# A change to a kernel

A Trainium2 kernel in Tile. Each change is traced through the code before it is run; then its result is given, and at the end why.

## The inputs

From the reference program:

~~~python
D_MODEL = 2048
BATCH = 1
SEQ = 128
DEPTH = 1
DEC_BATCH = 1
DEC_SEQ = 256
PAST_LEN = 128
GRID_W = 64
CHUNK = 128
EPS = 1e-6
M_HEADS = 4
M_DK = 256
M_DV = 256
M_WIDTH = M_HEADS * M_DV
R_HEADS = 8
R_DK = 128
R_DV = 128
R_WIDTH = R_HEADS * R_DV
ROPE_BASE = 10000.0
ROPE_FREQS = R_DK // 4
S_HEADS = 16
S_P = 64
S_GROUPS = 2
S_N = 128
S_WIDTH = S_HEADS * S_P
CONV_W = 4
CONV_CH = S_WIDTH + 2 * S_GROUPS * S_N
D_FF = 4 * D_MODEL
N_BRANCH = 3
IN_SIZES = (M_HEADS * M_DK, M_HEADS * M_DK, M_WIDTH, M_WIDTH, 2 * M_HEADS, 2 * M_HEADS,
            R_HEADS * R_DK, R_HEADS * R_DK, R_WIDTH, R_WIDTH,
            S_WIDTH, CONV_CH, 2 * S_HEADS,
            N_BRANCH * D_MODEL)
IN_COLS = sum(IN_SIZES)
kernel_name = "hybrid_mlstm_retnet_ssd_diffusion_step"
_first_inputs = setup_inputs
_narrow_inputs = setup_inputs
~~~

The reference program's inputs, by name, type and shape:

~~~text
x_prompt: float32 [1, 128, 2048]
x_sample: float32 [1, 256, 2048]
c: float32 [1, 2048]
state_mlstm_C: float32 [1, 1, 2, 4, 256, 256]
state_mlstm_n: float32 [1, 1, 2, 4, 256]
state_mlstm_m: float32 [1, 1, 2, 4]
state_ret: float32 [1, 1, 2, 8, 128, 128]
state_ssd: float32 [1, 1, 2, 16, 64, 128]
c_ctx: float32 [2048]
w_mod: float32 [1, 2048, 12288]
b_mod: float32 [1, 12288]
norm_mix_g: float32 [1, 2048]
norm_mlp_g: float32 [1, 2048]
w_in: float32 [1, 2048, 16944]
m_igate_b: float32 [1, 2, 4]
m_fgate_b: float32 [1, 2, 4]
m_norm_g: float32 [1, 1024]
r_decay: float32 [1, 2, 8]
r_norm_g: float32 [1, 1024]
s_conv_w: float32 [1, 4, 1536]
s_conv_b: float32 [1, 1536]
s_dt_bias: float32 [1, 2, 16]
s_a_log: float32 [1, 2, 16]
s_d: float32 [1, 16]
s_norm_g: float32 [1, 1024]
w_br_m: float32 [1, 1024, 2048]
w_br_r: float32 [1, 1024, 2048]
w_br_s: float32 [1, 1024, 2048]
w_out: float32 [1, 2048, 2048]
w_ff1: float32 [1, 2048, 8192]
w_ff2: float32 [1, 8192, 2048]
final_norm_g: float32 [2048]
~~~

## The kernel

This version passes the check below. Parts that the changes do not touch are left out, as marked.

~~~python
from collections import deque
from contextlib import ExitStack
import concourse.bass as bass
import concourse.tile as tile
from concourse import mybir
from concourse._compat import with_exitstack
F32 = mybir.dt.float32
F32R = mybir.dt.float32r
AF = mybir.ActivationFunctionType
ALU = mybir.AluOpType
PSUM = bass.MemoryType.PSUM
DRAM = bass.MemoryType.DRAM
D = 2048
T = 384
KT = D // 128
DFF = 8192
EPS = 1e-6
MQ, MK, MV, MO, MI = 0, 1024, 2048, 3072, 4096
RQ, RK, RV, RG = 4112, 5136, 6160, 7184
SZ, SX, SDT, GL = 8208, 9232, 10768, 10800
GRP = ((0, 0, 128), (1, 128, 384))
CW = {}
CWID = 0
for _n, _s in (("ident", 128), ("wkp", 2), ("sel2", 2), ("mm", 1), ("dm", 1), ("dmm", 1), ("sgn", 1), ("eps", 2),
               ("triU", 128), ("triL", 128), ("bigF", 128), ("bigB", 128), ("ones", 128),
               ("relF", 128), ("relB", 128), ("pqF", 128), ("pqB", 128),
               ("cosq", 128), ("sinq", 128), ("cosk", 128), ("sink", 128)):
    CW[_n] = (CWID, _s)
    CWID += _s
CW0, CW1 = CW["triU"][0], CW["relF"][0]
class Block:
    def __init__(self, kind, operand, evac, kt, post=None, pre=None, sync=False):
        self.kind, self.operand, self.evac, self.kt = kind, operand, evac, kt
        self.post, self.pre, self.sync, self.ps, self.pops = post, pre, sync, None, 0
        self.work, self.hold = [], 0
@with_exitstack
def hybrid_step(ctx: ExitStack, tc: tile.TileContext, cpack, x_prompt, x_sample, c, state_mlstm_C,
                state_mlstm_n, state_mlstm_m, state_ret, state_ssd, c_ctx, w_mod, b_mod, norm_mix_g,
                norm_mlp_g, w_in, m_igate_b, m_fgate_b, m_norm_g, r_decay, r_norm_g, s_conv_w, s_conv_b,
                s_dt_bias, s_a_log, s_d, s_norm_g, w_br_m, w_br_r, w_br_s, w_out, w_ff1, w_ff2,
                final_norm_g, y_prompt, y_sample, new_C, new_n, new_m, new_ret, new_ssd):
    nc = tc.nc
    act, dve, pool, pe, sp = nc.scalar, nc.vector, nc.gpsimd, nc.tensor, nc.sync
    RAWB, SPB = 6, 3
    class Pool:
        def __init__(self, name, side="left", space=None):
            self.st = ExitStack()
            kw = {"space": space} if space is not None else {"side": side, "reuse_waits": "tile"}
            self.p = self.st.enter_context(tc.tile_pool(name=name, bufs=1, **kw))
        def __call__(self, shape, name, bufs=1, tag=None, dt=F32):
            return self.p.tile(shape, dt, name=name, tag=tag or name, bufs=bufs)
        def close(self):
            self.st.close()
    psum = Pool("psum", space=PSUM)
    dram = Pool("dram", space=DRAM)
    cst = Pool("cst")
    strm = Pool("strm")
    hp = Pool("hp")
    P = {}
    def bank(name="sb"):
        return psum([128, 512], name, bufs=4, tag="s")
    def gbank(name="gb"):
        return psum([128, 512], name, bufs=4, tag="g")
    def raw_tile():
        return strm([128, 1024], "raw", bufs=RAWB)
    def r3(ap, a):
        return ap.rearrange("p (a b) -> p a b", a=a)
    def rnd(out, in_, **kw):
        act.activation(out=out, in_=in_, func=AF.Copy, **kw)
    def tt(eng, out, a, b, op):
        eng.tensor_tensor(out=out, in0=a, in1=b, op=op)
    def bcast(ap, axis, n):
        u = ap.unsqueeze(axis)
        s = list(u.shape)
        s[axis] = n
        return u.to_broadcast(s)
    def mm(out, l, r, start=True, stop=True):
        pe.matmul(out, l, r, start=start, stop=stop)
    def tp(out, in_):
        n = in_.shape[0]
        pe.transpose(out, in_, ident[0:n, 0:n])
    raw_list, unit_list = [], []
    raws, splits, done = {}, {}, set()
    pos = {"raw": 0, "split": 0, "used": 0}
    pend_evac, bg, delayed = [], deque(), []
    tune = {"bg": 1, "rate": 0.0, "due": 0.0, "pops": 3, "mx": 0}
    mods = deque()
    def strip(w, c0, kt, operand, evac, kind="A", row0=0, post=None, pre=None, sync=False, hold=0):
        uk, ncol = (2, 512) if kind == "B5" else (4, 256)
        blk = Block(kind, operand, evac, kt, post, pre, sync)
        blk.pops, blk.hold = tune["pops"], hold
        for k0 in range(0, kt, uk):
            a = row0 + k0 * 128
            raw_list.append((w[a:a + uk * 128, c0:c0 + ncol].rearrange("(k p) f -> p k f", p=128), uk))
            unit_list.append((blk, len(raw_list) - 1, k0, uk))
            tune["due"] += tune["rate"]
            if mods and tune["due"] >= 1:
                m = mods.popleft() + (tune["mx"],)
                tune["due"] -= 3 if m[2] == 7 else 1
                raw_list.append((mod_src(*m[:3]), 2))
                unit_list.append((Block("M", m, None, KT), len(raw_list) - 1, 0, 1))
    def raw_done(i):
        done.add(i)
        while pos["used"] in done:
            done.discard(pos["used"])
            pos["used"] += 1
    def emit_raws():
        while pos["raw"] < min(len(raw_list), pos["used"] + RAWB):
            src, nk = raw_list[pos["raw"]]
            t = raw_tile()
            sp.dma_start(out=r3(t, nk), in_=src)
            raws[pos["raw"]] = t
            pos["raw"] += 1
    def emit_splits(n):
        while pos["split"] < min(n, len(unit_list)):
            i = pos["split"]
            blk, ri, k0, uk = unit_list[i]
            emit_raws()
            while ri not in raws:
                pop_mods(1)
                emit_raws()
            if blk.kind != "M":
                s = raws.pop(ri)
                hi = strm([128, 1024], "whi", bufs=SPB, dt=F32R)
                lo = strm([128, 1024], "wlo", bufs=SPB, dt=F32R)
                rnd(hi, s)
                tt(dve, lo, s, hi.bitcast(F32), ALU.subtract)
                splits[i] = (r3(hi, uk), r3(lo, uk))
                raw_done(ri)
            pos["split"] += 1
    def flush_evac():
        for b in pend_evac:
            b.evac(b.ps)
            b.ps = None
            if b.post:
                b.post()
        pend_evac.clear()
    def later(n, fn):
        delayed.append([n, fn])
    def run_delayed(everything=False):
        cur = delayed[:]
        delayed.clear()
        for e in cur:
            e[0] -= 1
            if e[0] <= 0 or everything:
                e[1]()
            else:
                delayed.append(e)
    def bg_steps(n):
        while n and bg:
            try:
                next(bg[0])
                n -= 1
            except StopIteration:
                bg.popleft()
    def drain():
        while bg:
            bg_steps(1)
    def products(blk):
        n = blk.kt - 1
        if blk.kind == "A":
            for k, wh, wl in blk.work:
                ah, al = blk.operand(k)
                for cc in range(2):
                    o, q = blk.ps[cc][:, 0:T], slice(128 * cc, 128 * cc + 128)
                    mm(o, wh[:, q], ah, k == 0, False)
                    mm(o, wh[:, q], al, False, False)
                    mm(o, wl[:, q], ah, False, k == n)
        elif blk.kind == "B2":
            for k, wh, wl in blk.work:
                ah, al = blk.operand(k)
                for t in range(3):
                    o, q = blk.ps[t // 2][:, 256 * (t % 2):256 * (t % 2) + 256], slice(128 * t, 128 * t + 128)
                    mm(o, ah[:, q], wh, k == 0 and t == 2, False)
                    mm(o, ah[:, q], wl, False, False)
                    mm(o, al[:, q], wh, False, k == n and t > 0)
        else:
            for t in range(3):
                o, q = blk.ps[t], slice(128 * t, 128 * t + 128)
                for k, wh, wl in blk.work:
                    ah, al = blk.operand(k)
                    mm(o, ah[:, q], wh, k == 0, False)
                    mm(o, ah[:, q], wl, False, False)
                    mm(o, al[:, q], wh, False, k == n)
    def run_units():
        for i, (blk, ri, k0, uk) in enumerate(unit_list):
            if k0 == 0 and blk.sync:
                flush_evac()
            emit_splits(i + SPB)
            emit_raws()
            run_delayed()
            if k0 == 0 and blk.pre:
                blk.pre()
            if blk.kind == "M":
                mod_tile(*blk.operand, raws.pop(ri), ri)
                continue
            wh, wl = splits.pop(i)
            end = k0 + uk == blk.kt
            if k0 == 0:
                blk.ps = [gbank(), gbank()] + ([bank()] if blk.kind == "B5" else [])
                if blk.kind == "B2":
                    mm(blk.ps[0], zcol, zero, True, False)
            blk.work.extend((k0 + kk, wh[:, kk], wl[:, kk]) for kk in range(uk))
            if end or not blk.hold or k0 + blk.hold * uk < blk.kt:
                products(blk)
                blk.work = []
            bg_steps(tune["bg"])
            pop_mods(blk.pops)
            flush_evac()
            if end:
                pend_evac.append(blk)
        flush_evac()
    cp = cst([128, CW1], "cp")
    def K(n):
        o, s = CW[n]
        return cp[:, o:o + s] if o < CW1 else P["cr"][:, o - CW1:o - CW1 + s]
    ident, ones = K("ident"), K("ones")
    start = Pool("start", "right")
    xt = start([128, 3, D], "xt")
    xsrc = [x_prompt[0], x_sample[0, 0:128], x_sample[0, 128:256]]
    crow = start([32, 128], "crow")
    vr1 = start([64, 128], "vr1")
    def rows(v):
        return v.rearrange("(a b) -> a b", b=128)
    sp.dma_start(out=crow[0:16], in_=rows(c_ctx))
    sp.dma_start(out=crow[16:32], in_=rows(c[0]))
    sp.dma_start(out=cp[:, 0:CW0], in_=cpack[:, 0:CW0])
    for i in range(3):
        sp.dma_start(out=xt[:, i], in_=xsrc[i])
    for o, v in ((0, norm_mix_g[0]), (16, norm_mlp_g[0]), (32, b_mod[0, 0:D]), (48, b_mod[0, D:2 * D])):
        sp.dma_start(out=vr1[o:o + 16], in_=rows(v))
    biasv = cst([128, 1], "biasv")
    alog = cst([64, 1], "alog")
    m0 = cst([64, 1], "m0")
# ... lines 235 to 239 left out
    def colv(v):
        return v.rearrange("(a b) -> a b", b=1)
    later_loads = deque()
    def load_later(dst, src):
        later_loads.append(lambda: sp.dma_start(out=dst, in_=src))
    cs = cst([128, KT, 32], "cs")
    pool.memset(cs, 0.0)
    zero = cs[0:1].bitcast(mybir.dt.bfloat16)[:, :, 32:64]
    zcol = cs[0:1].bitcast(mybir.dt.bfloat16).rearrange("p k (m e) -> p (k m) e", e=8)[:, :, 4]
    pt = bank()
    tp(pt[:, 0:32], crow)
    for v in range(2):
        act.activation(out=cs[:, :, v], in_=pt[:, 16 * v:16 * v + 16], func=AF.Silu)
    pt = bank()
    tp(pt[:, 0:64], vr1)
    vec = cst([128, 164], "vec")
    dve.tensor_copy(out=vec[:, 0:64], in_=pt[:, 0:64])
# ... lines 257 to 262 left out
    def take_vectors(vr2, vr3):
        p = bank()
        tp(p[:, 0:84], vr2)
        tp(p[:, 84:100], vr3)
        dve.tensor_copy(out=vec[:, 64:164], in_=p[:, 0:100])
    scr_mod = dram([2, 2, D], "scr_mod")
    macc = cst([128, 2, 512], "macc")
    dq, half = deque(), []
    waiting, ready = [], set()
    def mod_src(m, q, r):
        o = m * D + 512 * q
        return w_mod[0, 256 * r:256 * r + 256, o:o + 512].rearrange("(k p) f -> p k f", p=128)
    def mod_init(m, q):
        o = m * D + 512 * q
        for v in range(2):
            sp.dma_start(out=macc[0:1, v], in_=b_mod[0:1, o:o + 512])
    def mod_begin():
        if quarters:
            m, q = quarters.popleft()
            dq.extendleft((None, None, lambda: mod_init(m, q), None, lambda: pool.memset(macc, 0.0), None, None))
    def mod_tile(m, q, r, mx, t, ri):
        t = r3(t, 2)
        def first():
            for v, kk in ((0, 0), (0, 1), (1, 0), (1, 1))[:2 + mx]:
                dve.scalar_tensor_tensor(out=macc[:, v], in0=t[:, kk], scalar=cs[:, 2 * r + kk, v:v + 1], in1=macc[:, v],
                                         op0=ALU.mult, op1=ALU.add)
            if mx < 2:
                half.append(second)
            else:
                raw_done(ri)
        def second():
            for kk in range(mx, 2):
                act.activation(out=t[:, kk], in_=t[:, kk], func=AF.Copy, scale=cs[:, 2 * r + kk, 1:2])
                tt(pool, macc[:, 1], macc[:, 1], t[:, kk], ALU.add)
            raw_done(ri)
# ... lines 298 to 300 left out
    def mod_end(m, q):
        p = bank()
        if m in (3, 4):
            for j in range(4):
                for v in range(2):
                    mm(p[:, 2 * j + v:2 * j + v + 1], macc[:, v, 128 * j:128 * j + 128], ones[:, 0:1])
            kk = slice(4 * q, 4 * q + 4)
            pv = r3(p[:, 0:8], 4)
            if m == 3:
                dve.tensor_copy(out=shF[:, kk], in_=pv)
            else:
                dve.scalar_tensor_tensor(out=scF[:, kk], in0=pv, scalar=1.0, in1=bcast(gmlp[:, kk], 2, 2),
                                         op0=ALU.add, op1=ALU.mult)
        else:
            for v in range(2):
                mm(p[32 * v:32 * v + 32], ones[:, 0:32], macc[:, v])
            row = macc[0:64, 0]
            act.copy(out=row, in_=p[0:64])
# ... lines 319 to 324 left out
    def gf_load(q):
        if "gf" not in P:
            waiting.append(q)
            return
        ready.add(q)
        for v in range(2):
            sp.dma_start(out=P["gf"][:, v, 512 * q:512 * q + 512],
                         in_=scr_mod[1, v, 512 * q:512 * q + 512].partition_broadcast(128))
    def pop_mods(n):
        while half:
            half.pop()()
        while n and dq:
            f = dq.popleft()
            if f is None:
                break
            f()
            n -= 1
# ... lines 342 to 347 left out
    for i in range(3):
        act.activation(out=junk[:, D * i:D * i + D], in_=xt[:, i], func=AF.Square, accum_out=ss[:, i:i + 1])
    act.activation(out=rst, in_=ss, func=AF.Sqrt, scale=1.0 / D, bias=K("eps")[:, 0:1])
    dve.reciprocal(out=rst, in_=rst)
    scA, shA, scF, shF = (cst([128, KT, 2], n) for n in ("scA", "shA", "scF", "shF"))
    hhi = hp([128, KT, T], "hhi", dt=F32R)
    hlo = hp([128, KT, T], "hlo", dt=F32R)
    groups = [(k, 1) for k in range(4)] + [(k, 2) for k in range(4, KT, 2)]
    NG = len(groups)
    todo, mraw, wraw, wsp, mps = deque(), {}, {}, {}, {}
    held = {"m": 0, "w": 0}
    units = [(g, u) for g in range(NG) for u in range(2 * groups[g][1])]
    for g, (k0, n) in enumerate(groups):
        seq = [("m", (g, m, hf), w_mod[0, 1024 * hf:1024 * hf + D // n, m * D + 128 * k0:m * D + 128 * k0 + 128 * n], KT // n)
               for m in (1, 0) for hf in range(n)]
        ws = [("w", (g, u), w_in[0, 128 * k0:128 * k0 + 128 * n, GL + D + 1024 // n * u:GL + D + 1024 // n * u + 1024 // n], n)
              for u in range(2 * n)]
        todo.extend(seq + ws if n == 1 else seq[0:2] + ws[0:2] + seq[2:4] + ws[2:4])
    def st_pump():
        while todo and held[todo[0][0]] < (4 if todo[0][0] == "m" else RAWB):
            kind, key, src, nk = todo.popleft()
            held[kind] += 1
            t = start([128, 2048], "mraw", bufs=4) if kind == "m" else raw_tile()
            sp.dma_start(out=r3(t, nk), in_=src.rearrange("(k p) f -> p k f", p=128))
            (mraw if kind == "m" else wraw)[key] = r3(t, nk)
    def st_scale(g):
        k0, n = groups[g]
        xi = xt[:, :, 128 * k0:128 * k0 + 128 * n]
        tt(pool, xi, xi, bcast(rst, 2, 128 * n), ALU.mult)
    def st_gemv(g, m):
# ... lines 378 to 383 left out
        for hf in range(n):
            t = mraw.pop((g, m, hf))
            nk = KT // n
            for kk in range(nk):
# ... lines 388 to 391 left out
        if m == 0:
            p = mps.pop(g)
            mps[g] = macc[:, g % 2, 0:256 * n]
            act.copy(out=mps[g], in_=p[:, 0:256 * n])
# ... lines 396 to 398 left out
    def st_vec(g):
        if g >= NG:
            return
        k0, n = groups[g]
        r = mps.pop(g)
        p = bank()
        for j in range(2 * n):
            mm(p[:, 2 * j:2 * j + 2], r[:, 128 * j:128 * j + 128], K("sel2"))
        kk = slice(k0, k0 + n)
        tt(dve, scA[:, kk], r3(p[:, 0:2 * n], n), bcast(b_sc[:, kk], 2, 2), ALU.add)
        tt(dve, scA[:, kk], scA[:, kk], bcast(gmix[:, kk], 2, 2), ALU.mult)
        tt(dve, shA[:, kk], r3(p[:, 2 * n:4 * n], n), bcast(b_sh[:, kk], 2, 2), ALU.add)
    def st_build(g):
        if g >= NG:
            return
        k0, n = groups[g]
        for k in range(k0, k0 + n):
            p = bank()
            for c_ in range(3):
                tp(p[:, 128 * c_:128 * c_ + 128], xt[:, c_, 128 * k:128 * k + 128])
            t = start([128, T], "ht", bufs=2)
            for v, a, b in GRP:
                if k % 2 or n == 1:
                    act.activation(out=t[:, a:b], in_=p[:, a:b], func=AF.Identity, scale=scA[:, k, v:v + 1],
                                   bias=shA[:, k, v:v + 1])
                else:
                    dve.tensor_scalar(out=t[:, a:b], in0=p[:, a:b], scalar1=scA[:, k, v:v + 1],
# ... lines 426 to 428 left out
    def st_split(i, eng=dve):
# ... lines 430 to 433 left out
        w = 1024 // n
        s_ = wraw.pop((g, u))
        hi = strm([128, n, w], "whi", bufs=SPB, dt=F32R)
        lo = strm([128, n, w], "wlo", bufs=SPB, dt=F32R)
        rnd(hi, s_)
        tt(eng, lo, s_, hi.bitcast(F32), ALU.subtract)
# ... lines 440 to 442 left out
    def st_half(i, half):
        g, u = units[i]
        k0, n = groups[g]
        if half:
            st_split(i + 2)
        wh, wl = wsp[i]
        nc_ = 8 // n
        for c_ in range(nc_ // 2 * half, nc_ // 2 * half + nc_ // 2):
            p = gbank()[:, 0:T]
            q = slice(128 * c_, 128 * c_ + 128)
            for kk in range(n):
                k = k0 + kk
                mm(p, wh[:, kk, q], hhi[:, k], kk == 0, False)
                mm(p, wh[:, kk, q], hlo[:, k], False, False)
                mm(p, wl[:, kk, q], hhi[:, k], False, kk == n - 1)
            a = acc[:, nc_ * u + c_]
            if g == 0:
                act.copy(out=a, in_=p)
            elif n == 1 and c_ % 2:
                t = start([128, T], "at", bufs=2)
                act.copy(out=t, in_=p)
# ... lines 464 to 469 left out
    def g_prep(hf):
        gh = strm([128, 8, 128], "gh", bufs=SPB, dt=F32R, tag="whi")
        gl_ = strm([128, 8, 128], "gl_", bufs=SPB, dt=F32R, tag="wlo")
        pool.memset(gh.bitcast(F32), 0.0)
        pool.memset(gl_.bitcast(F32), 0.0)
# ... lines 475 to 490 left out
    def st_m1(g):
        st_gemv(g, 1)
    def st_m0(g):
        st_gemv(g, 0)
    nxt = {1: {0: (st_m1, st_m0), 1: (st_vec, st_build)}, 2: {1: (st_m1,), 3: (st_m0,), 4: (st_vec,), 5: (st_build,)}}
    i = 0
    for g, (k0, n) in enumerate(groups):
        if g == 4:
            vr2, vr3 = start([84, 128], "vr2", tag="vr1"), start([16, 128], "vr3", tag="crow")
# ... lines 500 to 516 left out
        for h_ in range(4 * n):
            if g == NG - 1 and h_ in (4, 6):
                g_prep(h_ // 2 - 2)
            st_half(i + h_ // 2, h_ % 2)
# ... lines 521 to 525 left out
    def h_op(k):
        return hhi[:, k], hlo[:, k]
    gps = gbank()
    for k in range(KT):
        gh, gl_ = gates_w[k // 8]
        mm(gps[:, 0:T], gh[:, k % 8], hhi[:, k], k == 0, False)
        mm(gps[:, 0:T], gh[:, k % 8], hlo[:, k], False, False)
        mm(gps[:, 0:T], gl_[:, k % 8], hhi[:, k], False, k == KT - 1)
    for r_ in range(2):
# ... lines 535 to 548 left out
    def gates():
# ... lines 550 to 561 left out
        dve.reciprocal(out=p, in_=p)
# ... lines 563 to 595 left out
        CS = zp[0:64]
# ... lines 597 to 627 left out
        TT, E = M, u[0:64]
# ... lines 629 to 674 left out
    def m_evac_q(h):
        def f(ps):
            t = Pm([128, 2, T], "qT", bufs=2)
            for i in range(2):
                act.copy(out=t[:, i], in_=ps[i][:, 0:T])
            heads[h] = {"q": t}
        return f
    def m_evac_k(h):
        def f(ps):
            t = Pm([128, 2, T], "kT", bufs=2)
            for i in range(2):
                dve.tensor_scalar(out=t[:, i], in0=ps[i][:, 0:T], scalar1=0.0625, scalar2=None, op0=ALU.mult)
            heads[h]["k"] = t
        return f
    def m_evac_v(h):
        def f(ps):
            t = Pm([128, 3, 258], "v1", bufs=2)
            pool.memset(t[:, :, 256:258], 1.0)
            act.copy(out=t[:, 0:2, 0:256], in_=r3(ps[0], 2))
            dve.tensor_copy(out=t[:, 2, 0:256], in_=ps[1][:, 0:256])
            heads[h]["v"] = t
            bg.append(m_scan(h))
        return f
    def m_scan(h):
        H = heads.pop(h)
# ... lines 700 to 724 left out
        for d in range(2):
            W = Pm([128, T], "W", bufs=2)
# ... lines 727 to 766 left out
        for c_ in range(3):
            q = slice(128 * c_, 128 * c_ + 128)
            ps_ = []
            for d in range(2):
# ... lines 771 to 773 left out
                if c_:
                    S = C0 if c_ == 1 + d else C1
# ... lines 776 to 793 left out
        dve.reciprocal(out=sq[:, 0:3], in_=sq[:, 0:3])
# ... lines 795 to 804 left out
    def m_evac_o(h):
        def f(ps):
            if h == 3:
                drain()
            for i in range(2):
                sg = Pm([128, T], "sg", bufs=2)
                act.activation(out=sg, in_=ps[i][:, 0:T], func=AF.Sigmoid)
                tt(pool, y_m[:, 2 * h + i], y_m[:, 2 * h + i], sg, ALU.mult)
        return f
# ... lines 814 to 816 left out
    W = w_in[0]
    bg.append(gates())
    for h in range(4):
        tune.update(rate=0.65 if h else 0.0, pops=2)
# ... lines 821 to 840 left out
    SS = {}
    def s_begin():
        SS["xc"] = {}
        SS["bc"] = P["s"]([128, 4, T], "bc")
# ... lines 845 to 863 left out
            def finish():
                for i, (xp, ac) in enumerate(acs):
                    ct = 2 * j + i
                    if ct < 8 and ct % 4 == 0:
                        SS["xc"][ct // 4] = Ps([128, 4, T], "xc")
                    o = SS["xc"][ct // 4][:, ct % 4] if ct < 8 else SS["bc"][:, ct - 8]
                    act.activation(out=o[:, 0:128], in_=ac[:, 0:128], func=AF.Silu)
                    act.activation(out=o[:, 128:384], in_=ac[:, 131:387], func=AF.Silu)
                if j in (1, 3):
                    bg.append(s_scan(j // 2))
            later(1, finish)
        return f
    def s_scan(g):
        Ps, bc, y_s = P["s"], SS["bc"], P["y_s"]
        xc = SS["xc"]
        BT, CT = bc[:, g], bc[:, 2 + g]
# ... lines 880 to 882 left out
        def load(n):
            if n < 6:
                c_, d = cd[n]
                t = Cbs[n] = Ps([128, 8, 128], "Cb", bufs=5)
                r0 = 32 * d + 16 + 8 * g
                sp.dma_start(out=t, in_=scr[2, r0:r0 + 8, 128 * c_:128 * c_ + 128].partition_broadcast(128))
        def decay(n):
            c_, d = cd[n]
            t, r0 = Cbs[n], 32 * d + 16 + 8 * g
            for j in range(8):
                a = colA[:, c_, r0 + j:r0 + j + 1]
                if j < 4:
                    act.activation(out=t[:, j], in_=t[:, j], func=AF.Relu, scale=-1.0, bias=a)
                else:
                    dve.tensor_scalar(out=t[:, j], in0=t[:, j], scalar1=a, scalar2=0.0, op0=ALU.subtract, op1=ALU.min)
            act.activation(out=t[:, 0:4], in_=t[:, 0:4], func=AF.Exp, scale=-1.0)
            act.activation(out=t[:, 4:8], in_=t[:, 4:8], func=AF.Exp)
        def weigh(n):
            c_, d = cd[n]
            t = Cbs[n]
            tt(dve, t, t, bcast(cbm[:, d, 128 * c_:128 * c_ + 128], 1, 8), ALU.mult)
            xd = xds[n] = Ps([128, 512], "xd", bufs=4, tag="t2")
            tt(pool, r3(xd, 8), r3(xtok[:, c_], 8), bcast(colC[:, c_, hd[d]], 2, 64), ALU.mult)
        def pipe(n):
            if n < 6:
                decay(n)
            if 1 <= n <= 6:
                weigh(n - 1)
            if n >= 3 and n % 2:
                outs((n - 3) // 2)
            load(n + 2)
# ... lines 914 to 992 left out
        for j in range(4):
            p_ = bank()
            i = 4 * g + j
            for c_ in range(3):
                tp(p_[:, 128 * c_:128 * c_ + 128], ys[:, c_, 128 * j:128 * j + 128])
            act.copy(out=y_s[:, i], in_=p_[:, 0:T])
            if j % 2:
                yield
    def s_evac_z(j):
        def f(ps):
# ... lines 1003 to 1008 left out
            for i in range(2):
# ... lines 1010 to 1013 left out
                s2 = Ps([128, T], "s2_", bufs=2, tag="ac")
                act.activation(out=sqs if ct == 0 else s2, in_=y_s[:, ct], func=AF.Square)
                if ct:
                    tt(pool, sqs, sqs, s2, ALU.add)
                pool.tensor_scalar(out=y_s[:, ct], in0=y_s[:, ct], scalar1=gs[:, ct:ct + 1], scalar2=None, op0=ALU.mult)
        return f
    def s_end():
        p_ = bank()
        mm(p_[:, 0:T], ones, SS["sqs"])
        run_delayed(True)
        P["s"].close()
        P["hl"] = Pool("hl", "right")
        Rs = P["Rs"] = P["hl"]([128, T], "Rs")
        act.activation(out=Rs, in_=p_[:, 0:T], func=AF.Sqrt, scale=1.0 / 1024, bias=K("eps")[:, 0:1])
        dve.reciprocal(out=Rs, in_=Rs)
        P["yhi"] = P["hl"]([128, 8, T], "yhi", dt=F32R)
        P["ylo"] = [None] * 8
        P["r"] = Pool("pr", "right")
        r_begin()
        yield
    tune["rate"] = 0.0
    strip(W, SX + 1024, KT, h_op, s_conv(4))
    strip(W, SX + 1280, KT, h_op, s_conv(5))
    for j in range(4):
        strip(W, SX + 256 * j, KT, h_op, s_conv(j))
    ahead = set((1, j) for j in range(8))
    def gate_ahead(b, j, pool_, tag):
        def f(ps):
            for i in range(2):
                sg = P[pool_]([128, T], "ga_", bufs=2, tag=tag)
                act.activation(out=sg, in_=ps[i][:, 0:T], func=AF.Sigmoid)
                later(1, lambda i=i, sg=sg: sp.dma_start(out=scr_g[b * KT + 2 * j + i], in_=sg))
        ahead.add((b, j))
        strip(W, GL + b * D + 256 * j, KT, h_op, f)
    tune.update(rate=0.25, pops=2, mx=2)
    for j in range(4):
        gate_ahead(0, j, "s", "ac")
    for j in range(4):
        strip(W, SZ + 256 * j, KT, h_op, s_evac_z(j), post=(lambda: bg.append(s_end())) if j == 3 else None)
    RR = {}
    def r_begin():
        Pr = P["r"]
        P["cr"] = Pr([128, CWID - CW1], "cr")
        sp.dma_start(out=P["cr"], in_=cpack[:, CW1:])
        act.activation(out=lg, in_=lg, func=AF.Exp)
        dve.tensor_scalar(out=lg, in0=lg, scalar1=-1.0, scalar2=None, op0=ALU.mult)
        RR["wk"], RR["g128"] = Pr([128, 16], "wk"), Pr([128, 16], "g128")
        for d in range(2):
            act.activation(out=RR["wk"][:, 8 * d:8 * d + 8], in_=lg[:, 8 * d:8 * d + 8], func=AF.Exp,
                           scale=K("wkp")[:, d:d + 1])
        act.activation(out=RR["g128"], in_=lg, func=AF.Exp, scale=128.0)
    def r_tok(ps):
        return [ps[0][:, 0:256], ps[0][:, 256:512], ps[1][:, 0:256]]
    def r_evac_qk(p, which):
        def f(ps):
            Pr = P["r"]
            t = Pr([128, 3, 256], which + "tok", bufs=2)
            src = r_tok(ps)
            act.activation(out=t[:, 0], in_=src[0], func=AF.Copy, scale=1.0 if which == "q" else 128.0 ** -0.5)
            for c_ in (1, 2):
                cos, sin = (K(n + which)[:, 64 * c_ - 64:64 * c_] for n in ("cos", "sin"))
# ... lines 1075 to 1084 left out
    def r_evac_v(p):
        def f(ps):
            t = P["r"]([128, 3, 256], "vtok", bufs=2)
            src = r_tok(ps)
            for c_ in range(3):
                act.copy(out=t[:, c_], in_=src[c_])
            heads[p]["v"] = t
            bg.append(r_scan(p))
        return f
    def r_scan(p):
        Pr = P["r"]
        Hd = heads.pop(p)
        qt, kt, v = Hd["q"], Hd["k"], Hd["v"]
        s0 = Pr([128, 2, 2, 128], "s0")
        for hh in range(2):
# ... lines 1100 to 1104 left out
        def decay(hh):
            h = 2 * p + hh
            Dm, e2 = Pr([128, 128], "Dm", bufs=2), Pr([128, 128], "e2")
            act.activation(out=Dm, in_=K("relF"), func=AF.Exp, scale=lg[:, h:h + 1])
            act.activation(out=e2, in_=K("relB"), func=AF.Exp, scale=lg[:, 8 + h:9 + h])
            tt(pool, Dm, Dm, K("triU"), ALU.mult)
            tt(pool, e2, e2, K("triL"), ALU.mult)
            tt(pool, Dm, Dm, e2, ALU.add)
            wq = Pr([128, 2, 128], "wq", bufs=2)
            for d, n in ((0, "pqF"), (1, "pqB")):
                act.activation(out=wq[:, d], in_=K(n), func=AF.Exp, scale=lg[:, 8 * d + h:8 * d + h + 1])
            Dms.append(Dm)
            wqs.append(wq)
        def squares(hh):
            jk = Pr([128, T], "jk", tag="sg", bufs=2)
            tt(dve, jk, o[:, hh], o[:, hh], ALU.mult)
            dve.tensor_reduce(out=rs[:, 3 * hh:3 * hh + 3], in_=r3(jk, 3), axis=mybir.AxisListType.X, op=ALU.add)
        for hh in range(2):
            h = 2 * p + hh
            hs = slice(128 * hh, 128 * hh + 128)
            if hh == 0:
                decay(0)
            else:
                squares(0)
            qT, kT = Pr([128, T], "qT"), Pr([128, T], "kT")
            for src, dst in ((qt, qT), (kt, kT)):
                p_ = bank()
                for c_ in range(3):
                    tp(p_[:, 128 * c_:128 * c_ + 128], src[:, c_, hs])
                act.copy(out=dst, in_=p_[:, 0:T])
            yield
# ... lines 1136 to 1138 left out
            for c_ in range(3):
                q = slice(128 * c_, 128 * c_ + 128)
                mm(sT[:, q], kT[:, q], qT[:, q])
            PT = Pr([128, T], "PT")
# ... lines 1143 to 1148 left out
            for d in range(2):
                for a, c_ in ((0, 0), (1, 1 + d)):
                    act.activation(out=vw[:, d, a], in_=v[:, c_, hs], func=AF.Copy,
                                   scale=RR["wk"][:, 8 * d + h:8 * d + h + 1])
            yield
            for d in range(2):
                for a, c_ in ((0, 0), (1, 1 + d)):
                    i = 2 * a + d
                    mm(u[:, 128 * i:128 * i + 128], kt[:, c_, hs], vw[:, d, a])
            so = Pr([128, 2, 128], "so", bufs=2)
            act.copy(out=so, in_=r3(u[:, 0:256], 2))
# ... lines 1160 to 1166 left out
            for c_ in range(3):
                q = slice(128 * c_, 128 * c_ + 128)
                mm(op[:, q], PT[:, q], v[:, c_, hs], True, c_ == 0)
                if c_:
                    for d in range(2):
                        S = s0[:, hh, d] if c_ == 1 + d else s1[:, d]
                        mm(op[:, q], qs[:, d, 128 * c_ - 128:128 * c_], S, False, d == 1)
            act.copy(out=o[:, hh], in_=op[:, 0:T])
            yield
        squares(1)
        yield
        act.activation(out=rs[:, 0:6], in_=rs[:, 0:6], func=AF.Sqrt, scale=1.0 / 128, bias=K("eps")[:, 0:1])
        dve.reciprocal(out=rs[:, 0:6], in_=rs[:, 0:6])
        for hh in range(2):
            tt(pool, r3(o[:, hh], 3), r3(o[:, hh], 3), bcast(rs[:, 3 * hh:3 * hh + 3], 2, 128), ALU.mult)
        yield
        yield
        for hh in range(2):
            i = 2 * p + hh
            p_ = bank()
            for c_ in range(3):
                tp(p_[:, 128 * c_:128 * c_ + 128], o[:, hh, 128 * c_:128 * c_ + 128])
            RR[i] = P["hl"]([128, T], "y_r", tag="ylo%d" % i)
            act.activation(out=RR[i], in_=p_[:, 0:T], func=AF.Copy, scale=gr[:, i:i + 1])
        yield
    def y_split(i, src):
        rnd(P["yhi"][:, i], src)
        if P["ylo"][i] is None:
            P["ylo"][i] = P["hl"]([128, T], "ylo%d" % i, dt=F32R)
        tt(dve, P["ylo"][i], src, P["yhi"][:, i].bitcast(F32), ALU.subtract)
    def r_evac_g(p):
        def f(ps):
            if p == 3:
                drain()
            for i in range(2):
                sg = P["r"]([128, T], "sg", bufs=2)
                act.activation(out=sg, in_=ps[i][:, 0:T], func=AF.Silu)
                tt(pool, sg, sg, RR[2 * p + i], ALU.mult)
                later(1, lambda i=i, sg=sg: y_split(2 * p + i, sg))
        return f
    def r_end():
        run_delayed(True)
        P["r"].close()
        P["g"] = Pool("pg", "right")
        P["mg"] = P["g"]([128, KT, T], "mg")
        g_load(0)
        g_load(1)
    tune.update(rate=0.35, pops=2, mx=2)
    for p in range(4):
        strip(W, RQ + 256 * p, KT, h_op, r_evac_qk(p, "q"), "B2")
        strip(W, RK + 256 * p, KT, h_op, r_evac_qk(p, "k"), "B2")
        strip(W, RV + 256 * p, KT, h_op, r_evac_v(p), "B2")
    for p in range(4):
        strip(W, RG + 256 * p, KT, h_op, r_evac_g(p), post=r_end if p == 3 else None)
    def y_op(k):
        return P["yhi"][:, k], P["ylo"][k]
    GG = {}
    seq = [(1, j) for j in range(8)] + [(0, j) for j in (4, 5, 6, 7, 0, 1, 2, 3)] + [(2, j) for j in range(8)]
    def g_load(n):
        if n < len(seq) and seq[n] in ahead:
            b, j = seq[n]
            sg = GG[n] = P["g"]([128, 2, T], "sg", bufs=3)
            o = b * KT + 2 * j
            sp.dma_start(out=sg, in_=scr_g[o:o + 2].rearrange("k p t -> p k t"))
    def g_evac(n):
        def f(ps):
            sg = GG[n] = P["g"]([128, 2, T], "sg", bufs=3)
            for i in range(2):
                act.activation(out=sg[:, i], in_=ps[i][:, 0:T], func=AF.Sigmoid)
                if seq[n][0] == 2:
                    tt(pool, sg[:, i], sg[:, i], P["Rs"], ALU.mult)
        return f
    def b_evac(n):
        def f(ps):
            b, j = seq[n]
            mg, sg = P["mg"], GG.pop(n)
            for i in range(2):
                k = 2 * j + i
                if b == 1:
                    tt(dve, mg[:, k], ps[i][:, 0:T], sg[:, i], ALU.mult)
                else:
                    tt(dve, sg[:, i], ps[i][:, 0:T], sg[:, i], ALU.mult)
                    tt(pool, mg[:, k], mg[:, k], sg[:, i], ALU.add)
            g_load(n + 2)
        return f
    def load_branch(src):
        def g():
            for i in range(0, 8, 2):
                y_split(i, src[:, i])
                y_split(i + 1, src[:, i + 1])
                if i < 6:
                    yield
        drain()
        bg.append(g())
        bg_steps(1)
    def mh_begin():
        hp.close()
        P["mh"] = Pool("mh", "left")
        P["mhi"] = P["mh"]([128, KT, T], "mhi", dt=F32R)
        P["mlo"] = P["mh"]([128, KT, T], "mlo", dt=F32R)
        for k in range(14):
            mg_split(k)
    def mg_split(k):
        rnd(P["mhi"][:, k], P["mg"][:, k])
        tt(dve, P["mlo"][:, k], P["mg"][:, k], P["mhi"][:, k].bitcast(F32), ALU.subtract)
    def merged_end():
        mg_split(14)
        mg_split(15)
        P["g"].close()
        P["hl"].close()
        P["ys"].close()
        ypm.close()
        gt.close()
        x2_begin()
        yield
    tune.update(rate=0.65, pops=2, mx=0)
    after = {7: lambda: load_branch(y_m), 15: lambda: load_branch(P["y_s"]), 23: lambda: bg.append(merged_end())}
    for n, (b, j) in enumerate(seq):
        if (b, j) not in ahead:
            strip(W, GL + b * D + 256 * j, KT, h_op, g_evac(n), post=mh_begin if n == 23 else None)
        strip((w_br_m, w_br_r, w_br_s)[b][0], 256 * j, 8, y_op, b_evac(n), post=after.get(n))
    tune.update(rate=0.5, pops=2)
    def x2_begin():
        P["x"] = Pool("px", "right")
        x2 = P["x2"] = P["x"]([128, 3, D], "x2")
        for i in range(3):
            later(2 * i + 1, lambda i=i: sp.dma_start(out=x2[:, i], in_=xsrc[i]))
        P["o"] = Pool("po", "right")
        ga = P["ga"] = P["o"]([128, 2, D], "ga")
        for v in range(2):
            later(2 * v + 2, lambda v=v: sp.dma_start(out=ga[:, v], in_=scr_mod[0, v].partition_broadcast(128)))
        P["sso"] = P["o"]([128, 3, 4], "sso")
        P["r2"] = P["o"]([128, 3], "r2")
        dve.memset(P["r2"], 1.0)
        P["xa"] = P["o"]([128, KT, T], "xa")
    def m_op(k):
        return P["mhi"][:, k], P["mlo"][:, k]
    def o_evac(n):
        def f(ps):
            x2, ga = P["x2"], P["ga"]
            q = slice(512 * n, 512 * n + 512)
            for i in range(3):
                t = P["o"]([128, 512], "to", bufs=3)
                tt(dve, t, ps[i], ga[:, min(i, 1), q], ALU.mult)
                tt(pool, x2[:, i, q], x2[:, i, q], t, ALU.add)
                later(2, lambda i=i, t=t: act.activation(out=t, in_=x2[:, i, q], func=AF.Square,
                                                         accum_out=P["sso"][:, i, n:n + 1]))
            bg.append(x2_turn(n))
        return f
    def turn(k, p):
        for v, a, b in GRP:
            act.activation(out=P["xa"][:, k, a:b], in_=p[:, a:b], func=AF.Copy, scale=scF[:, k, v:v + 1])
    def x2_turn(n):
        for k in range(4 * n, 4 * n + 4):
            yield
            p = bank()
            for i in range(3):
                tp(p[:, 128 * i:128 * i + 128], P["x2"][:, i, 128 * k:128 * k + 128])
            turn(k, p)
    def o_last(ps):
        x2, ga, o, r = P["x2"], P["ga"], P["o"], P["r2"]
        q = slice(1536, D)
        act.activation(out=r, in_=r, func=AF.Sqrt)
        tb = [gbank(), gbank(), bank(), bank()]
        rbp = bank()
        dg = o([128, 3, 128], "dg2")
        def close_tokens(i):
            t = o([128, 512], "to", bufs=3)
            tt(dve, t, ps[i], ga[:, min(i, 1), q], ALU.mult)
            tt(dve, x2[:, i, q], x2[:, i, q], t, ALU.add)
            act.activation(out=t, in_=x2[:, i, q], func=AF.Square, accum_out=P["sso"][:, i, 3:4])
            for j in range(4):
                tp(tb[j][:, 128 * i:128 * i + 128], x2[:, i, 1536 + 128 * j:1664 + 128 * j])
        for i in range(3):
            close_tokens(i)
        dve.tensor_reduce(out=r, in_=P["sso"], axis=mybir.AxisListType.X, op=ALU.add)
        act.activation(out=r, in_=r, func=AF.Sqrt, scale=1.0 / D, bias=K("eps")[:, 0:1])
        dve.reciprocal(out=r, in_=r)
        for i in range(3):
            dve.tensor_scalar(out=dg[:, i], in0=ident, scalar1=r[:, i:i + 1], scalar2=None, op0=ALU.mult)
            mm(rbp[:, 128 * i:128 * i + 128], ones, dg[:, i])
        for j in range(4):
            turn(12 + j, tb[j])
        rb = o([128, T], "rb")
        P["mh"].close()
        P["h2"] = Pool("h2", "left")
        hi = P["h2i"] = P["h2"]([128, KT, T], "h2i", dt=F32R)
        lo = P["h2l"] = P["h2"]([128, KT, T], "h2l", dt=F32R)
        xa = P["xa"]
        def make(ks):
            for k in ks:
                if k > 1 and k % 4:
                    tt(pool, xa[:, k], xa[:, k], rb, ALU.mult)
                else:
                    tt(dve, xa[:, k], xa[:, k], rbp[:, 0:T], ALU.mult)
                for v, a, b in GRP:
                    act.activation(out=hi[:, k, a:b], in_=xa[:, k, a:b], func=AF.Identity, bias=shF[:, k, v:v + 1])
                if k == 0:
                    act.copy(out=rb, in_=rbp[:, 0:T])
                for v, a, b in GRP:
                    dve.scalar_tensor_tensor(out=lo[:, k, a:b], in0=xa[:, k, a:b], scalar=shF[:, k, v:v + 1],
                                             in1=hi[:, k, a:b].bitcast(F32), op0=ALU.add, op1=ALU.subtract)
        def rest():
            make(range(6, 10))
            yield
            make(range(10, 14))
            yield
            make(range(14, 16))
            o.close()
            P["f"] = Pool("pf", "right")
            P["gf"] = P["f"]([128, 2, D], "gf")
            for n in waiting:
                gf_load(n)
            P["ahi"] = P["f"]([128, KT, T], "ahi", dt=F32R)
            P["alo"] = P["f"]([128, KT, T], "alo", dt=F32R)
            P["ssf"] = P["f"]([128, 3, 4], "ssf")
            P["rf"] = P["f"]([128, 3], "rf")
            dve.memset(P["rf"], 1.0)
            yield
        make(range(2))
        emit_splits(pos["split"] + 1)
        make(range(2, 6))
        bg.append(rest())
    for n in range(4):
        if n == 3:
            tune["rate"] = 0.0
        strip(w_out[0], 512 * n, KT, m_op, o_last if n == 3 else o_evac(n), "B5")
    def h2_op(k):
        return P["h2i"][:, k], P["h2l"][:, k]
    def a_op(k):
        return P["ahi"][:, k], P["alo"][:, k]
    def f1_evac(j):
        def f(ps):
            t = [P["f"]([128, T], "tr", bufs=2, tag="t2") for i in range(2)]
            for i in range(2):
                act.activation(out=t[i], in_=ps[i][:, 0:T], func=AF.Relu)
                tt(dve, t[i], t[i], t[i], ALU.mult)
            for i in range(2):
                k = 2 * j + i
                rnd(P["ahi"][:, k], t[i])
                tt(dve, P["alo"][:, k], t[i], P["ahi"][:, k].bitcast(F32), ALU.subtract)
        return f
    def f2_evac(fc, n):
        def f(ps):
            x2 = P["x2"]
            q = slice(512 * n, 512 * n + 512)
            assert n in ready
            for i in range(3):
                t = P["f"]([128, 512], "t2", bufs=2)
                tt(dve, t, ps[i], P["gf"][:, min(i, 1), q], ALU.mult)
                tt(pool, x2[:, i, q], x2[:, i, q], t, ALU.add)
            if fc == 3:
                later(2, lambda: f2_square(n))
        return f
    def f2_square(n):
        x2, q = P["x2"], slice(512 * n, 512 * n + 512)
        for i in range(3):
            act.activation(out=P["e"]([128, 512], "sj", bufs=2), in_=x2[:, i, q], func=AF.Square,
                           accum_out=P["ssf"][:, i, n:n + 1])
            tt(pool, x2[:, i, q], x2[:, i, q], P["fg"][:, q], ALU.mult)
    def f2_last(ps):
        x2, r = P["x2"], P["rf"]
        q = slice(1536, D)
        dst = [y_prompt[0], y_sample[0, 0:128], y_sample[0, 128:256]]
        act.activation(out=r, in_=r, func=AF.Sqrt)
        for i in range(3):
            c_ = r[:, i:i + 1]
            t = P["f"]([128, 512], "t2", bufs=2)
            tt(dve, t, ps[i], P["gf"][:, min(i, 1), q], ALU.mult)
            tt(dve, x2[:, i, q], x2[:, i, q], t, ALU.add)
            act.activation(out=t, in_=x2[:, i, q], func=AF.Square, accum_out=P["ssf"][:, i, 3:4])
            dve.tensor_reduce(out=c_, in_=P["ssf"][:, i], axis=mybir.AxisListType.X, op=ALU.add)
            act.activation(out=c_, in_=c_, func=AF.Sqrt, scale=1.0 / D, bias=K("eps")[:, 0:1])
            dve.reciprocal(out=c_, in_=c_)
            rnd(x2[:, i, 0:1024], x2[:, i, 0:1024], scale=c_)
            dve.tensor_scalar(out=x2[:, i, 1024:1536], in0=x2[:, i, 1024:1536], scalar1=c_, scalar2=None, op0=ALU.mult)
            dve.scalar_tensor_tensor(out=x2[:, i, q], in0=x2[:, i, q], scalar=c_, in1=P["fg"][:, q],
                                     op0=ALU.mult, op1=ALU.mult)
            for a, b in ((0, 1024), (1024, D)):
                sp.dma_start(out=dst[i][:, a:b], in_=x2[:, i, a:b])
    def h2_end():
        P["h2"].close()
        P["e"] = Pool("pe", "left")
        P["fg"] = P["e"]([128, D], "fg")
        sp.dma_start(out=P["fg"], in_=final_norm_g.partition_broadcast(128))
    for fc in range(4):
        for j in range(8):
            tune.update(rate=0.8 if j else 0.0, pops=2 if j else 0)
            strip(w_ff1[0], 2048 * fc + 256 * j, KT, h2_op, f1_evac(j), sync=fc == 0 and j == 0,
                  post=h2_end if fc == 3 and j == 7 else None)
        for n in range(4):
            end = fc == 3 and n == 3
            strip(w_ff2[0], 512 * n, KT, a_op, f2_last if end else f2_evac(fc, n), "B5", row0=2048 * fc, hold=3 if end else 0)
    assert not mods
    run_units()
# ... lines 1462 to 1469 left out
_INS = ["x_prompt", "x_sample", "c", "state_mlstm_C", "state_mlstm_n", "state_mlstm_m", "state_ret", "state_ssd",
        "c_ctx", "w_mod", "b_mod", "norm_mix_g", "norm_mlp_g", "w_in", "m_igate_b", "m_fgate_b", "m_norm_g",
        "r_decay", "r_norm_g", "s_conv_w", "s_conv_b", "s_dt_bias", "s_a_log", "s_d", "s_norm_g", "w_br_m",
        "w_br_r", "w_br_s", "w_out", "w_ff1", "w_ff2", "final_norm_g"]
_OUTS = [((1, 128, 2048), "float32"), ((1, 256, 2048), "float32"), ((1, 1, 2, 4, 256, 256), "float32"),
         ((1, 1, 2, 4, 256), "float32"), ((1, 1, 2, 4), "float32"), ((1, 1, 2, 8, 128, 128), "float32"),
         ((1, 1, 2, 16, 64, 128), "float32")]
def _constants():
# ... lines 1478 to 1480 left out
    def put(n, v):
        o, s = CW[n]
        cp[:, o:o + s] = v
    j, i = np.meshgrid(np.arange(128), np.arange(128), indexing="ij")
    put("ident", j == i)
    put("triU", j <= i)
    put("triL", j >= i)
# ... lines 1488 to 1492 left out
    put("pqB", 128 - i)
    put("ones", 1.0)
    inv = f(10000.0) ** (-np.arange(32, dtype=f) / f(32))
    pos = np.arange(256)
# ... lines 1497 to 1509 left out
    put("sgn", np.where(p < 64, 1.0, -1.0))
    put("eps", EPS)
    return cp
def kernel(**inputs):
    import numpy as _np
    import concourse.bacc as _bacc
    import concourse.tile as _tile
    from concourse import mybir as _mybir
    from concourse.bass_utils import run_bass_kernel_spmd as _run
    nc = _bacc.Bacc("TRN2", target_bir_lowering=False, num_devices=1)
    arrays, args = {}, []
    for name in ["cpack"] + _INS:
        a = _constants() if name == "cpack" else _np.ascontiguousarray(inputs[name])
        arrays[f"in_{name}_dram"] = a
        args.append(nc.dram_tensor(f"in_{name}_dram", a.shape, _mybir.dt.from_np(a.dtype), kind="ExternalInput").ap())
    for i, (shape, dtype) in enumerate(_OUTS):
        dt = _mybir.dt.from_np(_np.dtype(dtype))
        args.append(nc.dram_tensor(f"out_{i}_dram", shape, dt, kind="ExternalOutput").ap())
# ... lines 1528 to 1533 left out
~~~

## The check

Each version is built for the chip and then run in the instruction-level simulator with its race detector on. The run must end, and the outputs must be finite and agree with the reference within bounds. A version can fail by a data race, a semaphore race, a deadlock, NaN or inf, wrong values, a read of memory that it has not written, or a refusal by the build. The simulator fills memory that was never written with NaN and refuses most reads of bytes that still belong to an earlier tile. Tile gives a tile its slot at its first write; tiles of one tag take their slots in the order in which the code first writes them, while other ready work may be reordered; a deadlock over slots is found when the kernel is built.

## Change 1, to the kernel above

~~~diff
--- before.py
+++ after.py
@@ -32,7 +32,7 @@
     def __init__(self, kind, operand, evac, kt, post=None, pre=None, sync=False):
         self.kind, self.operand, self.evac, self.kt = kind, operand, evac, kt
         self.post, self.pre, self.sync, self.ps, self.pops = post, pre, sync, None, 0
-        self.work, self.hold = [], 0
+        self.work, self.hold, self.each = [], 0, None
 @with_exitstack
 def hybrid_step(ctx: ExitStack, tc: tile.TileContext, cpack, x_prompt, x_sample, c, state_mlstm_C,
                 state_mlstm_n, state_mlstm_m, state_ret, state_ssd, c_ctx, w_mod, b_mod, norm_mix_g,
@@ -85,10 +85,10 @@
     pend_evac, bg, delayed = [], deque(), []
     tune = {"bg": 1, "rate": 0.0, "due": 0.0, "pops": 3, "mx": 0}
     mods = deque()
-    def strip(w, c0, kt, operand, evac, kind="A", row0=0, post=None, pre=None, sync=False, hold=0):
+    def strip(w, c0, kt, operand, evac, kind="A", row0=0, post=None, pre=None, sync=False, hold=0, each=None):
         uk, ncol = (2, 512) if kind == "B5" else (4, 256)
         blk = Block(kind, operand, evac, kt, post, pre, sync)
-        blk.pops, blk.hold = tune["pops"], hold
+        blk.pops, blk.hold, blk.each = tune["pops"], hold, each
         for k0 in range(0, kt, uk):
             a = row0 + k0 * 128
             raw_list.append((w[a:a + uk * 128, c0:c0 + ncol].rearrange("(k p) f -> p k f", p=128), uk))
@@ -182,6 +182,8 @@
                     mm(o, ah[:, q], wh, k == 0, False)
                     mm(o, ah[:, q], wl, False, False)
                     mm(o, al[:, q], wh, False, k == n)
+                if blk.each and blk.work[-1][0] == n:
+                    blk.each(t, o)
     def run_units():
         for i, (blk, ri, k0, uk) in enumerate(unit_list):
             if k0 == 0 and blk.sync:
@@ -1323,30 +1325,37 @@
             for i in range(3):
                 tp(p[:, 128 * i:128 * i + 128], P["x2"][:, i, 128 * k:128 * k + 128])
             turn(k, p)
-    def o_last(ps):
+    def o_each(i, ps):
         x2, ga, o, r = P["x2"], P["ga"], P["o"], P["r2"]
         q = slice(1536, D)
-        act.activation(out=r, in_=r, func=AF.Sqrt)
-        tb = [gbank(), gbank(), bank(), bank()]
-        rbp = bank()
-        dg = o([128, 3, 128], "dg2")
-        def close_tokens(i):
-            t = o([128, 512], "to", bufs=3)
-            tt(dve, t, ps[i], ga[:, min(i, 1), q], ALU.mult)
-            tt(dve, x2[:, i, q], x2[:, i, q], t, ALU.add)
-            act.activation(out=t, in_=x2[:, i, q], func=AF.Square, accum_out=P["sso"][:, i, 3:4])
+        if i == 0:
+            act.activation(out=r, in_=r, func=AF.Sqrt)
+            P["tb"] = [gbank(), gbank(), bank(), bank()]
+            P["rbp"] = bank()
+            P["dg2"] = o([128, 3, 128], "dg2")
+        else:
+            o_turn(i - 1)
+        r_ = r[:, i:i + 1]
+        t = o([128, 512], "to", bufs=3)
+        tt(dve, t, ps, ga[:, min(i, 1), q], ALU.mult)
+        tt(dve, x2[:, i, q], x2[:, i, q], t, ALU.add)
+        act.activation(out=t, in_=x2[:, i, q], func=AF.Square, accum_out=P["sso"][:, i, 3:4])
+        dve.tensor_reduce(out=r_, in_=P["sso"][:, i], axis=mybir.AxisListType.X, op=ALU.add)
+        act.activation(out=r_, in_=r_, func=AF.Sqrt, scale=1.0 / D, bias=K("eps")[:, 0:1])
+        dve.reciprocal(out=r_, in_=r_)
+        dve.tensor_scalar(out=P["dg2"][:, i], in0=ident, scalar1=r_, scalar2=None, op0=ALU.mult)
+        if i == 2:
+            o_turn(2)
+    def o_turn(i):
+        q = slice(128 * i, 128 * i + 128)
+        for j in range(4):
+            tp(P["tb"][j][:, q], P["x2"][:, i, 1536 + 128 * j:1664 + 128 * j])
+        mm(P["rbp"][:, q], ones, P["dg2"][:, i])
+        if i == 0:
             for j in range(4):
-                tp(tb[j][:, 128 * i:128 * i + 128], x2[:, i, 1536 + 128 * j:1664 + 128 * j])
-        for i in range(3):
-            close_tokens(i)
-        dve.tensor_reduce(out=r, in_=P["sso"], axis=mybir.AxisListType.X, op=ALU.add)
-        act.activation(out=r, in_=r, func=AF.Sqrt, scale=1.0 / D, bias=K("eps")[:, 0:1])
-        dve.reciprocal(out=r, in_=r)
-        for i in range(3):
-            dve.tensor_scalar(out=dg[:, i], in0=ident, scalar1=r[:, i:i + 1], scalar2=None, op0=ALU.mult)
-            mm(rbp[:, 128 * i:128 * i + 128], ones, dg[:, i])
-        for j in range(4):
-            turn(12 + j, tb[j])
+                act.activation(out=P["xa"][:, 12 + j, q], in_=P["tb"][j][:, q], func=AF.Copy, scale=scF[:, 12 + j, 0:1])
+    def o_last(ps):
+        o, tb, rbp = P["o"], P.pop("tb"), P.pop("rbp")
         rb = o([128, T], "rb")
         P["mh"].close()
         P["h2"] = Pool("h2", "left")
@@ -1355,6 +1364,10 @@
         xa = P["xa"]
         def make(ks):
             for k in ks:
+                if k == 2:
+                    for j in range(4):
+                        act.activation(out=xa[:, 12 + j, 128:384], in_=tb[j][:, 128:384], func=AF.Copy,
+                                       scale=scF[:, 12 + j, 1:2])
                 if k > 1 and k % 4:
                     tt(pool, xa[:, k], xa[:, k], rb, ALU.mult)
                 else:
@@ -1390,7 +1403,8 @@
     for n in range(4):
         if n == 3:
             tune["rate"] = 0.0
-        strip(w_out[0], 512 * n, KT, m_op, o_last if n == 3 else o_evac(n), "B5")
+        strip(w_out[0], 512 * n, KT, m_op, o_last if n == 3 else o_evac(n), "B5", hold=3 if n == 3 else 0,
+              each=o_each if n == 3 else None)
     def h2_op(k):
         return P["h2i"][:, k], P["h2l"][:, k]
     def a_op(k):
~~~

### Trace

**Step 1, hunks in order.**
- `Block.__init__` gains `each = None`.
- `strip` gains the `each` argument and stores it on the block.
- `products`, B5 branch: `blk.each(t, o)` after the k loop of each t, when the last k in `blk.work` is n.
- `o_last` is split into `o_each` (slice 1536:2048 of x2, r2, sso, to, dg2, tb, rbp), `o_turn` (transposes, the rbp matmul, a copy of columns 0:128 into xa 12..15) and a short `o_last`.
- `make` gains a `k == 2` branch copying columns 128:384 of the tb banks to xa 12..15.
- The w_out strip n=3 gets `hold=3` and `each=o_each`.

**Step 2, when `each` fires.** B5 has uk=2 and kt=16, so n is 15. The condition `k0 + blk.hold * uk < blk.kt` is k0+6<16. Units k0=0..8 multiply at once, 10 and 12 are held, and 14 is `end`. At k0=8 the last work item is k=9, so there is no call. At k0=14 the work is k=10..15 and `blk.work[-1][0] == n` holds for t=0,1,2. Each call follows `mm(o, al[:, q], wh, False, k == n)` with k=15, so the bank is complete. Blocks with `each` None stay unchanged. k=0 was issued with start at the first unit, and the three t groups sit in three banks, so holding cannot clear another group's bits.

**Step 3, does hold=3 strand the split slots?** `whi` and `wlo` have SPB=3 slots. Call the k0=14 unit e. At unit e-2, `emit_splits(i + SPB)` traces split e, which takes the slot of e-3 (k0=8); its products are already traced. At unit e-1, split e+1 needs the slot of e-2, whose matmuls are traced only at e. At unit e, split e+2 likewise needs the slot of e-1. The block `f2_last` never met this, since nothing follows it. So here a first write precedes, in code, the readers that must free its slot.

**Step 4, is that a cycle?** The held matmuls need splits e-2, e-1 and e, mhi/mlo, and the banks of ps. All three splits have slots without e+1. Raw e is loaded within the six-tile window and its slot comes from an already consumed raw. Between the t groups, `o_each` needs x2, ga, sso, r2, to and dg2, and `o_turn` needs tb and rbp. None reads split e+1 or a later raw. The slot is given at first write, and other ready work may pass the blocked ACT copy and DVE subtract, so the matmuls and the `o_each` work can be placed, the release follows, and split e+1 follows that. Within the tag, first-write order e, e+1, e+2 is kept. The cost is a stall, and the dependency graph is acyclic.

**Step 5, PSUM slots.** Tag g has 4: ps[0], ps[1], tb[0], tb[1]. Tag s has 4: ps[2], tb[2], tb[3], rbp. Both are exactly full. Could background work hold one? `x2_turn(2)` is appended in unit 0's flush; units 1..5 run it, with k=11 and StopIteration at unit 5 (k0=10). It is gone before unit 7. `pop_mods` after the last products may reach `mod_end`, whose `bank()` takes the slot of ps[2]; its last reader, `tt(dve, t, ps, ...)` of i=2, is traced by then and does not depend on `mod_end`. The block of w_ff1 is `sync=True`, so `o_last` is traced before its `gbank()` calls, and these get the slots of ps[0] and ps[1].

**Step 6, bank sharing between engines.** `o_turn(0)` lets ACT read columns 0:128 of tb[j], and `o_turn(1)` lets PE write columns 128:256 of the same bank. The Trainium skill's PSUM page makes this a collision even at disjoint columns if simultaneous. Tile's bank tracker orders every two-engine pair on one bank of a tensor, so these accesses alternate. The same covers DVE and ACT on rbp in `make`. Each transpose and each rbp matmul starts its own group and nothing later accumulates there; cleared bits leave the data of the earlier column ranges intact.

**Step 7, statistics.** `sso[:, i, 0:3]` must be written before the reduce. The squares for n=2 are `later(2, ...)` from unit 0's flush and run at unit 2; column 3 is written in `o_each`. The reduce is [128,4] to [128,1] along X, the form `f2_last` uses. The initial Sqrt of the whole r reads the memset ones, and each column is then overwritten in code order. The diagonal uses column i with `ident`, so `ones` times dg2 broadcasts r[i] over columns 128i..128i+127 of rbp, as before. These same-engine and cross-engine dependences go through tiles, and Tile supplies the waits.

**Step 8, xa 12..15.** Columns 0:128 are written in `o_turn(0)` with scale index 0; columns 128:384 at `k == 2` with index 1. That equals GRP. The first reads of xa[12] are in `make(range(10, 14))` inside `rest`, queued after `make(range(2, 6))`, where k=2 occurs once. All three transposes into each tb bank precede that copy. No allocation of tag s or g stands between `o_turn` and it in `o_last`.

**Step 9, is scF 12..15 ready earlier?** Its reader moves from the next block's first unit to before `pop_mods` of unit e. The quarter order is in left-out lines. From printed rates, with a quarter costing 10, about 34+8+22+62 is spent before w_out and 12 more in n=0..2, more than the 120 that twelve quarters (m=2,3,4) cost; m=5 is wanted last. Nothing printed puts m=4 in the narrow gap.

**Step 10, names, operands and space.** `P["tb"]`, `P["rbp"]` and `P["dg2"]` are set at i=0, before `o_turn(0)` is called at i=1 and before the pops. ACT and DVE are the only PSUM readers, and the Pool path still multiplies by `rb` in SBUF, copied at k=0. Tile shapes and tags to, dg2 and rb are unchanged, so no space grows. `P["mh"].close()` still comes after all matmuls reading mhi and mlo are traced, and dg2 lives in pool o, closed later in `rest`.

**Step 11, weighing.** No fault follows from the printed lines. The riskiest new access is the write of split e+1 into the slot of held unit e-2; it is closed by slot assignment at first write and by held matmuls that need nothing from it. The remaining doubt is a slot deadlock at build. The forecast is a pass.

Verdict before the run: it passes the check (chance of passing: 80 in 100).

### Result

The version deadlocked.

~~~text
DeadlockException: Deadlock detected!
Tile whi_16072 (needed by I-16074, InstActivation from kernel.py::69) is waiting for a slot of tag 'whi' (without tag= or offset=, a tile's tag is its name) of pool 'strm' (bufs=3); all of that tag's slots are held by whi_15997, whi_16028, whi_16060.
Tile raw_16076 (needed by I-16077, InstDMACopy from kernel.py::111) is waiting for a slot of tag 'raw' (without tag= or offset=, a tile's tag is its name) of pool 'strm' (bufs=6); all of that tag's slots are held by raw_15932, raw_15938, raw_15966, raw_16001, raw_16032, raw_16064.
If the tiles on a line above must be live at the same time, raise bufs= for their tag or give some of them another tag.
  line 1542, in kernel: with _tile.TileContext(nc) as tc:
~~~

## Trying a fix

Call the `k0=14` unit e. `whi_15997`, `whi_16028` and `whi_16060` are the splits of e-2, e-1 and e. `whi_16072`, written by I-16074, is split e+1, traced at unit e-1. `raw_16076` merely waits for the raw I-16074 reads. `hold=3` on `w_out` moves the readers of e-2 to unit e, after that write. Step 3 saw this order; step 4 wrongly trusted reordering to undo it. The chain is likely: t=2's products stand on PE behind `o_turn(0)`, whose `dg2` needs ACT's square and root, behind I-16074, which needs t=2's products to free e-2. A repair must trace the held products before the next block's splits. `run_units` is the place: `hold` and `each` stay. `f2_last` also holds, but no unit follows it.

~~~diff
--- before.py
+++ after.py
@@ -189,5 +189,5 @@
             if k0 == 0 and blk.sync:
                 flush_evac()
-            emit_splits(i + SPB)
+            emit_splits(i + (min(SPB, (blk.kt - k0) // uk) if blk.hold else SPB))
             emit_raws()
             run_delayed()
@@ -207,4 +207,6 @@
                 products(blk)
                 blk.work = []
+                if end and blk.hold:
+                    emit_splits(i + SPB)
             bg_steps(tune["bg"])
             pop_mods(blk.pops)
~~~

The limits are three, two and one splits at `k0=10`, 12 and 14, so nothing past e is written before the held products. Then e+1 and e+2 take the slots of e-2 and e-1, and `o_last` traces e+3 into that of e, all with readers already traced. The raw window stays six. The remaining risk is what the deadlock hid: the exactly full PSUM tags, `mod_end`'s bank, or `scF` in left-out order. A pass is likelier. Chance of passing: 82 in 100.

The patched version passed the check.

The pass confirms that tracing the held products before the next block's first split cures the fault for the check; `hold=3` and `each` stay. The PE chain through `o_turn(0)`, given as likely, is not proven, and the patched version was not run on a chip. Given up is the tracing of splits e+1 and e+2 ahead of the held products. No run tested either hunk alone, so the need for the second is open. That a repair must trace the held products first was too strict: more slots for `whi` and `wlo`, as the message offers, were not tried.

## Why change 1 failed

The blocked write follows from the rule stated under the check: a tile gets its slot at its first write, in code order within a tag. What decides is that the kernel is traced inside `with tc.manual_schedule():`, in left-out lines: each engine issues its instructions in the order written, so other ready work may not pass the blocked write on its engine. Before the change, each `w_out` unit traced its products at once, before the split that would reuse their slots. `f2_last`, the only strip with `hold`, had no unit after it.

On a chip. The build stops while the instructions are being ordered, so no program exists and nothing reaches a chip.

The trace in hindsight. Step 3 found the place: "a first write precedes, in code, the readers that must free its slot". Step 4 dismissed it with "other ready work may pass the blocked ACT copy and DVE subtract". It took a data graph without a cycle as enough.

It listed what `o_each` and `o_turn` need between the t groups, but did not ask what happens if each engine's work stays in code order. ACT and DVE work traced after the blocked split then feeds `mm(P["rbp"][:, q], ones, P["dg2"][:, i])`, which stands on PE ahead of the t=2 products. That this chain closed the deadlock is likely; the message does not name it.

Step 11 repeated the error when it called the write of split e+1 closed, although it named a slot deadlock as the remaining doubt. A count would have shown the risk: three held units and two splits, e+1 and e+2, traced ahead of their products, against three slots. The patched version bounds the splits while products are held, and traces the rest after them.

To carry over. When products of a streamed block are deferred, count held units plus splits traced ahead against `bufs`. If a tile's first write is traced before its slot's last readers, and those readers, or work ahead of them on their engine, may need work that stands behind that write, do not rely on reordering to free the slot.
